# A change to a kernel

A Trainium2 kernel in Tile. Each change is traced through the code before it is run; then its result is given, and at the end why.

## The inputs

From the reference program:

~~~python
D_MODEL = 1024
BATCH = 1
SEQ = 4096
DEPTH = 1
D_MIX = D_MODEL
D_ATTN = D_MIX // 2
D_POOL = D_MIX - D_ATTN
HEAD_DIM = 64
N_Q_HEADS = D_ATTN // HEAD_DIM
N_KV_HEADS = 2
Q_PER_KV = N_Q_HEADS // N_KV_HEADS
D_KV = N_KV_HEADS * HEAD_DIM
WINDOW = 128
BLOCK = 128
N_BUCKETS = 32
MAX_DISTANCE = 128
POOL_WINDOWS = (2, 4, 8, 16)
N_POOL_GROUPS = len(POOL_WINDOWS)
POOL_GROUP = D_POOL // N_POOL_GROUPS
D_IN = 2 * D_ATTN + 2 * D_KV + 2 * D_POOL
EPS = 1e-6
NEG = -1e30
kernel_name = "hymba_bidir_swa_pool_hybrid"
_drawn_inputs = setup_inputs
def setup_inputs(seed: int = 0) -> dict:
    key = jax.random.key(seed)
    ks = jax.random.split(key, 10)
    f32 = jnp.float32
    x = jax.random.normal(ks[0], (BATCH, SEQ, D_MODEL), f32)
    pre_norm_g = 1.0 + 0.05 * jax.random.normal(ks[1], (DEPTH, D_MODEL), f32)
    w_in = jax.random.normal(ks[2], (DEPTH, D_MODEL, D_IN), f32) * D_MODEL ** -0.5
    rel_bias = 0.5 * jax.random.normal(ks[3], (N_BUCKETS, N_Q_HEADS), f32)
    attn_sink = 0.5 * jax.random.normal(ks[4], (DEPTH, N_Q_HEADS), f32)
    pool_w = jax.random.normal(ks[5], (DEPTH, N_POOL_GROUPS, POOL_GROUP, POOL_GROUP), f32) * POOL_GROUP ** -0.5
    pool_scale = 1.0 + 0.1 * jax.random.normal(ks[6], (DEPTH, D_POOL), f32)
    w_out = jax.random.normal(ks[7], (DEPTH, D_MIX, D_MODEL), f32) * D_MIX ** -0.5
    post_norm_g = 1.0 + 0.05 * jax.random.normal(ks[8], (DEPTH, D_MODEL), f32)
    return {"x": x, "pre_norm_g": pre_norm_g, "w_in": w_in, "rel_bias": rel_bias,
            "attn_sink": attn_sink, "pool_w": pool_w, "pool_scale": pool_scale,
            "w_out": w_out, "post_norm_g": post_norm_g}
def setup_inputs(seed=0):
    import zlib
    import numpy as np
    out = dict(_drawn_inputs(seed))
    spreads = {}
    factors = {'attn_sink': 8.0}
    for name, (base, spread) in spreads.items():
        noise = np.random.default_rng([zlib.crc32(name.encode()), seed]).standard_normal(out[name].shape)
        drawn = base * np.exp(spread * noise) if base else spread * noise
        out[name] = __import__('jax').numpy.asarray(drawn.astype(out[name].dtype))
    for name, factor in factors.items():
        out[name] = (out[name] * factor).astype(out[name].dtype)
    return out
~~~

## The kernel

This version passes the check below. Parts that the changes do not touch are left out, as marked.

~~~python
from contextlib import ExitStack
import numpy as np
import concourse.bass as bass
import concourse.tile as tile
from concourse import mybir
from concourse._compat import with_exitstack
F32 = mybir.dt.float32
F16 = mybir.dt.float16
BF16 = mybir.dt.bfloat16
I32 = mybir.dt.int32
AF = mybir.ActivationFunctionType
ALU = mybir.AluOpType
PSUM = bass.MemoryType.PSUM
DRAM = bass.MemoryType.DRAM
P = 128
S = 4096
D = 1024
# ... lines 18 to 20 left out
NB = S // P
# ... lines 22 to 30 left out
B_K, B_V, B_Q = 0, 1, 2
SB = 12
O11, O12, O21, O22, OT1, OT2, OT4, OT3 = range(8)
HK = KT // 2
UT = 2 * P
NU = S // UT
# ... lines 37 to 44 left out
class Steps:
# ... lines 46 to 67 left out
    def run(self):
        n_steps = len(self.steps)
        users = [[] for _ in range(n_steps)]
        open_deps = []
        for n, s in enumerate(self.steps):
# ... lines 73 to 84 left out
        while left:
            best = None
            for e, ns in waiting.items():
                if ns:
                    t = max(free[e], min(ready[n] for n in ns))
                    if best is None or t < best[0]:
# ... lines 91 to 96 left out
            _, us, _, _, _, _, dma = self.steps[n]
# ... lines 98 to 109 left out
        self.begun, self.end = begun, max(free.values())
        for n in sorted(range(n_steps), key=lambda n: (begun[n], n)):
            _, _, _, fn, args, _, _ = self.steps[n]
            fn(*args)
@with_exitstack
def hybrid_layer(ctx: ExitStack, tc, io, out):
    nc = tc.nc
    ctx.enter_context(nc.allow_low_precision("float16 pairs that carry a float32"))
    const = ctx.enter_context(tc.tile_pool(name="const", bufs=1))
    comm = ctx.enter_context(tc.tile_pool(name="comm", bufs=2))
    dram = ctx.enter_context(tc.tile_pool(name="dram", bufs=1, space=DRAM))
    gemm = ctx.enter_context(tc.tile_pool(name="gemm", bufs=1, space=PSUM))
# ... lines 122 to 136 left out
    gaf = const.tile([P, 1], F32, name="gaf")
# ... lines 138 to 152 left out
    x_scr = dram.tile([NU, P, 2, 2, HK, UT], F16, name="x_scr")
    yp_scr = dram.tile([NB, P, 4, P], F32, name="yp_scr")
    ga_scr = dram.tile([NB, P, 4, P], F32, name="ga_scr")
# ... lines 156 to 177 left out
    with ExitStack() as actx:
# ... lines 179 to 208 left out
        for q, places in ((GP, (4, 5, 6, 7, 6, 3, 20, 2)), (UU, (12, 13, 14, 15, 14, 11, 0, 10)),
                          (GA, (16, 17, 18, 19, 18, 8, 1, 9))):
            for op, i in enumerate(places):
# ... lines 212 to 243 left out
        def t_scalar(eng, out, in0, s1, op0, s2=None, op1=None):
            if op1 is None:
                eng.tensor_scalar(out=out, in0=in0, scalar1=s1, scalar2=None, op0=op0)
            else:
                eng.tensor_scalar(out=out, in0=in0, scalar1=s1, scalar2=s2, op0=op0, op1=op1)
# ... lines 249 to 255 left out
        def square(m, i, src):
# ... lines 257 to 265 left out
        x_blk = [io["x"][b * P : (b + 1) * P, :] for b in range(NB)]
# ... lines 267 to 275 left out
        def tok(u):
            return slice(u * UT, u * UT + UT)
# ... lines 278 to 298 left out
        def gain_scale():
            m2 = comm.tile([P, 1], F32, name="m2", tag="m2")
            V.tensor_reduce(out=m2, in_=bc.pop("g"), axis=mybir.AxisListType.X, op=ALU.max)
# ... lines 302 to 314 left out
        def first_sum():
            bc["s"] = spread_tile(2, 1)
            for i in range(2):
                nc.tensor.matmul(
                    bc["s"][:, i : i + 1], xsq[:, 3, 0, i * P : (i + 1) * P], onesf[:, 0:1],
                    start=(i == 0), stop=True, skip_group_check=True,
                )
        def first_eps():
            t_scalar(V, ssq[0][:, 0:2], bc.pop("s"), EPS, ALU.add)
# ... lines 324 to 327 left out
        def spread(m, i):
            nc.tensor.matmul(
                bc[m][:, i * P : (i + 1) * P], rs4[:, i : i + 1].to_broadcast([P, P]), ident,
                start=True, stop=True, skip_group_check=True,
# ... lines 332 to 340 left out
        def norm(m, c, b, ts=slice(0, T)):
# ... lines 342 to 347 left out
        def b_out(m, c, v, u=None):
            x = xb[m % 2][:, :, :, v, c, :]
            return x.rearrange("p u b t -> p b u t") if u is None else x[:, u]
        def b_in(m, c, u=None):
            n = n_view(m, c)
            return n.rearrange("p b (u t) -> p b u t", u=2) if u is None else n[:, :, tok(u)]
# ... lines 354 to 378 left out
        do("POOL", 0.8, -3, first_root, slice(0, 2), r=["mhalf", "ssq0"], w=["rs0"])
        for i, t, k in ((2, xn1, "xn"), (3, NT[:, 2 * D : 3 * D], "ts")):
            ld(-2.5 + 0.1 * i, t, x_blk[i], 0.5, w=[k])
            do("ACT", 1.3, 14 + 0.1 * i, square, 0, i, t, w=[k, f"ssq0.{i}"])
        do("POOL", 1.0, -3, root, 0, slice(2, 4), r=["mhalf", "ssq0.2", "ssq0.3"], w=["rs1"])
# ... lines 384 to 417 left out
        def w_norm(z, group, i, n, b):
            if i == 0:
                n2_t[group] = psa.tile([P, n, P], F32, name=f"n2{group}", tag=f"n2{b}")
            for k in range(KT):
                nc.tensor.matmul(
                    n2_t[group][:, i], ones16, sqt[z][:, k * P : (k + 1) * P], start=(k == 0),
                    stop=(k == KT - 1), skip_group_check=True,
                )
        def w_scale(group, cols):
            scale_pow(sw[:, cols], n2_t.pop(group), 1e-20, W_SCALE)
# ... lines 428 to 431 left out
        def norms(keys, last, views, reads, group, cols):
            n, b = len(views), turn("n2")
            for i, (key, view, r) in enumerate(zip(keys, views, reads)):
# ... lines 435 to 438 left out
            do("DVE", 1.5, last, w_scale, group, cols, r=["gs"], w=[f"n2{b}", f"sw{group}"])
# ... lines 440 to 450 left out
        def pair(q, op, i, scale, key, group):
            src, r, w = raws[q][:, i], quarter_keys(q, i), f"w{slot[q, op]}"
            do("ACT", act(D) + 0.1, key, w_high, q, op, src, scale, r=r + [f"sw{group}"],
               w=[f"{w}h"])
            do("DVE", dve(D), key + 0.1, w_low, q, op, src, scale,
               r=r + [f"sw{group}", f"{w}h"], w=[f"{w}l"])
        def plain_weights(q, scales, groups, keys):
            for i, op in enumerate((A11, A12, A21, A22)):
                pair(q, op, i, scales[i // 2], keys[i], groups[i // 2])
        def sum_weights(q, scale, group, key, step, eng, again=False):
            e = G if eng == "POOL" else V
            us = pool(D) if eng == "POOL" else dve(D)
            a11, a12, a21, a22 = (raws[q][:, i] for i in range(4))
# ... lines 464 to 466 left out
            if again:
                for n, op in enumerate((A11, A12, A22)):
# ... lines 469 to 472 left out
            pair(q, S1, 3, scale, key + 0.5 * step, group)
            add(a21, a11, a21, 0, 2, 2, ALU.subtract, key)
            pair(q, S3, 2, scale, key + 1.5 * step, group)
            add(a11, a22, a11, 3, 0, 0, ALU.subtract, key + step)
            add(a12, a12, a11, 1, 0, 1, ALU.subtract, key + 2 * step)
            pair(q, S2, 0, scale, key + 2.5 * step, group)
            pair(q, S4, 1, scale, key + 3.5 * step, group)
        norms([5, 5], 5, [tile_view(GP, i) for i in (0, 1)], [tile_keys(GP, i) for i in (0, 1)],
              "ga", slice(0, 2))
        norms([13, 13], 13, [tile_view(GP, i) for i in (2, 3)], [tile_keys(GP, i) for i in (2, 3)],
              "gb", slice(2, 4))
        def gp_gates():
            w_gates(cg0, slice(0, 4))
        def gp_flags():
# ... lines 487 to 491 left out
            w_gates(cg[:, 0:4], slice(0, 4))
# ... lines 493 to 495 left out
        plain_weights(GP, (sw[:, 0:1], sw[:, 2:3]), ("ga", "gb"), (9.5, 12.5, 16.0, 17.0))
        bank_t = {}
        y_n = [0]
        def bank(name, tag):
            if tag == "v":
                return psa.tile([P, 2, 2 * P], F32, name=name, tag="v")
            return gemm.tile([P, 2, 2 * P], F32, name=name, tag=f"acc{tag}")
        def mult(b, q, op, x, first, last, ks=range(HK)):
            for k in ks:
                for s in range(2):
                    for wv, xv in ((0, 0), (1, 0), (0, 1)):
                        nc.tensor.matmul(
                            b[:, s], wq[:, slot[q, op], wv, s, k, :], x[:, xv, k, :],
                            start=(first and k + s + wv + xv == 0),
                            stop=(last and k == HK - 1 and xv == 1),
                            skip_group_check=True,
                        )
        def product(bk, tag, q, op, x, first, last, ks=range(HK)):
            if first and ks[0] == 0:
                bank_t[bk] = bank(bk, tag)
            mult(bank_t[bk], q, op, x, first, last, ks)
# ... lines 517 to 524 left out
        def u_place(a, h):
            return ubuf[:, 2 * a : 2 * a + 2, 16 + h * UT : 16 + h * UT + UT]
        def s_place(a, h):
            return sg[:, 2 * a : 2 * a + 2, 8 + h * UT : 8 + h * UT + UT]
# ... lines 529 to 546 left out
        def plain(q, base):
            ops = {(0, 0): A11, (0, 1): A12, (1, 0): A21, (1, 1): A22}
            for n, (a, h) in enumerate(((0, 0), (1, 0), (0, 1), (1, 1))):
                tag = (2, "v", 0, 1)[tag_n[0] % 4]
                tag_n[0] += 1
                bk, bkey = f"plain{q}{a}{h}", f"bank{tag}"
                for kh in range(2):
                    for k in range(HK):
                        op = ops[a, kh]
                        do("PE", 0.66, base + SL * (2 * n + kh) + 0.66 * k, product, bk, tag, q, op,
# ... lines 557 to 559 left out
                if q == GP:
                    do("ACT", act(512) + 0.1, t,
                       lambda a=a, h=h, bk=bk: silu(
                           s_place(a, h), bank_t.pop(bk), a, GP, cg0),
                       r=["gates"], w=[bkey, f"sg{a}{h}"])
                elif q == UU:
                    do("ACT", act(512), t,
                       lambda a=a, h=h, bk=bk: u_scale(u_place(a, h), bank_t.pop(bk)),
                       r=extra[UU], w=[bkey, f"u{a}{h}"])
                else:
                    (i,) = ccs(1)
                    do("ACT", act(512) + 0.1, t,
                       lambda a=a, h=h, bk=bk, i=i: silu(cc[i], bank_t.pop(bk), a, GA),
# ... lines 573 to 577 left out
        def quad(m, q, g):
            base = M1 + SL * 7 * g
            y = g % 2
            Y, X, W = f"bank{y}", "bank2", "bankv"
# ... lines 582 to 585 left out
            def prod(slot, bk, tag, bkey, op, x, xk, first, last):
                for k in range(HK):
                    do("PE", SL / 4, base + SL * (slot + 0.25 * k), product, bk, tag, q, op, x,
                       first, last, range(k, k + 1),
# ... lines 590 to 597 left out
            def done(slot, bk, c, ck, bkey, a, h, final):
                def go():
                    z = bank_t.pop(bk) if final else bank_t[bk]
# ... lines 601 to 631 left out
            if q == UU:
                do("ACT", act(512), base + SL * 9 - EV,
                   lambda: A.activation(u_place(1, 0), bank_t.pop(yb), AF.Copy,
                                        scale=uf),
                   r=extra[q], w=[Y, "u10"])
            elif q == GP:
                do("ACT", act(512) + 0.1, base + SL * 9 - EV,
                   lambda: silu(s_place(1, 0), bank_t.pop(yb), 1, GP),
                   r=extra[q], w=[Y, "sg10"])
            else:
                c, ck = cc[ids[3]], f"cc{ids[3]}"
                do("ACT", act(512) + 0.1, base + SL * 9 - EV,
                   lambda: silu(c, bank_t.pop(yb), 1, GA), r=extra[q], w=[Y, ck])
# ... lines 645 to 700 left out
        norms(range(24, 28), 28, [tile_view(GA, i) for i in range(4)],
              [tile_keys(GA, i) for i in range(4)], "a4", slice(4, 8))
        def ga_flags():
            w_gates(cg[:, 4:8], slice(4, 8))
            t_scalar(V, gaf, sc[:, 4:5], GA_EVAC * H_SCALE, ALU.mult)
# ... lines 706 to 709 left out
        def u_prod(j, half):
            pp = n2_t["up", j, half] = psa.tile(
                [P, 4, P], F32, name=f"wup{j}_{half}", tag=f"wup{half}"
# ... lines 713 to 743 left out
        do("DVE", 1.5, U0 + 18, w_scale, "u4", slice(8, 12), r=["gs"], w=[f"n2{b}", "swu4", "u4"])
# ... lines 745 to 756 left out
        def prepare(m):
            key = start(m) - 55
            b = m % 2
            for i in range(4):
# ... lines 761 to 763 left out
                do("ACT", 1.3, t, square, m, i, xn, w=[k, f"ssq{m % 2}.{i}"])
            do("POOL", 1.0, key + 3, root, m, slice(0, 4), r=[f"ssq{m % 2}.{i}" for i in range(4)] + ["mhalf"],
# ... lines 766 to 786 left out
        def total_scale(name, cols):
            scale_of(sw[:, cols], n2_t.pop(name), 1e-20, W_SCALE)
            t_scalar(V, sc[:, cols], sw[:, cols], gh, ALU.mult)
            V.reciprocal(isc[:, cols], sc[:, cols])
        def wb_steps(j, key):
# ... lines 792 to 796 left out
            if j == B_V:
                norms([key], key + 2, [raw], [[rk]], f"b{j}", slice(si, si + 1))
            else:
                z, b = turn("sq"), turn("n2")
                do("ACT", act(D) + 0.2, key, total_square, z, raw, j, r=[rk], w=[f"sqt{z}", f"tot{j}"])
                do("PE", 0.1, key + 0.5, total_norm, j, slice(j, j + 1), b, r=["onesf", f"tot{j}"],
                   w=[f"n2{b}"])
                do("DVE", 1.3, key + 2, total_scale, j, slice(si, si + 1), r=["gs"],
# ... lines 805 to 858 left out
        def bias_scales():
            t_scalar(V, nsink, row_t["sk"], -1.0, ALU.mult)
            for h in range(NH):
                q = SB + B_Q + h % 4
                hs, qs, ks = slice(h, h + 1), slice(q, q + 1), slice(SB + B_K, SB + B_K + 1)
                tt(V, invc[:, hs], sc[:, qs], sc[:, ks], ALU.mult)
                tt(V, negc[:, hs], isc[:, qs], isc[:, ks], ALU.mult)
# ... lines 866 to 881 left out
        def out_sigma():
            m2 = comm.tile([P, 1], F32, name="m2", tag="m2")
            V.tensor_reduce(out=m2, in_=n2_t.pop("out"), axis=mybir.AxisListType.X, op=ALU.add)
# ... lines 885 to 888 left out
        def out_steps(key):
# ... lines 890 to 901 left out
            do("PE", 0.1, key + 33, total_norm, "out", slice(0, KT), b,
# ... lines 903 to 922 left out
        def wo_steps(k, key):
            w, v, t = RAW[:, 0], RAW[:, 1], RAW[:, 2]
            LO, HI = slice(0, 512), slice(512, D)
# ... lines 926 to 929 left out
            wo_keep(k, 0, O11, key + 2, 0)
# ... lines 931 to 934 left out
            wo_keep(k, 1, O21, key + 8, 1)
# ... lines 936 to 940 left out
            wo_keep(k, 0, OT4, key + 20, 3)
# ... lines 942 to 975 left out
    ps_s = ctx.enter_context(tc.tile_pool(name="ps_s", bufs=1, space=PSUM, reuse_waits="tile"))
    s_t = [ps_s.tile([P, 2, 512], F32, name=f"s{jj}") for jj in range(2)]
    ps_o = ctx.enter_context(tc.tile_pool(name="ps_o", bufs=1, space=PSUM, reuse_waits="tile"))
    wo = {
        o: pb1.tile([P, 2, HK, 512], F16, name=f"wo{o}")
        for o in (O11, O21, O22, OT1, OT2, OT4, OT3)
    }
    wo[O12] = wo[OT4]
    gpost = pb1.tile([P, D], F32, name="gpost")
    RK = 4 * UT
    k_all = pb1.tile([P, 2, RK], F16, name="k_all")
    q_t, v_t = {}, {}
# ... lines 988 to 992 left out
    def split(dst_h, dst_l, acc):
        nc.scalar.mul(dst_h, acc, QKV_EVAC)
        nc.vector.scalar_tensor_tensor(
            out=dst_l, in0=acc, scalar=QKV_EVAC, in1=dst_h, op0=ALU.mult, op1=ALU.subtract
        )
    def project_t(acc, j, x):
        n = 0
        for k in range(KT):
            kh, kt = divmod(k, HK)
            for w, v in ((wb_h, 0), (wb_l, 0), (wb_h, 1)):
                nc.tensor.matmul(
                    acc, w[:, j, k, :], x[:, kh, v, kt, :],
# ... lines 1005 to 1007 left out
    pt, p_t, nm_t, den_t, rd_t, pn_t = {}, {}, {}, {}, {}, {}
    def keys(b):
        return [kb for kb in range(3) if 0 <= b - 1 + kb < NB]
    plan = []
    def due(t, fn, *args):
        plan.append((t, len(plan), fn, args))
    def scores(b, half):
        u, tl = divmod(b, 2)
        tl *= P
        kbs = keys(b)
        nk = len(kbs) * P
        k0 = (b - 1 + kbs[0]) * P % RK
        cut = min(nk, RK - k0)
        segs = [(0, cut, k0)] + ([(cut, nk, 0)] if cut < nk else [])
        seen = [
            (32 * i * (kbs[0] == 0), nk - (96 - 32 * i) * (kbs[-1] == 2)) if b < NB - 2 else (0, nk)
            for i in range(4)
        ]
        for jj in range(2):
            s_ps = s_t[jj]
            for n, (qi, ki) in enumerate(((0, 0), (1, 0), (0, 1))):
                for s0, s1, kc in segs:
                    for hq, (lo, hi) in enumerate(seen):
                        c0, c1 = max(s0, lo), min(s1, hi)
                        for gg in range(2):
                            a = slice(64 * gg, 64 * gg + 64)
                            qs = slice(32 * hq, 32 * hq + 32)
                            nc.tensor.matmul(
                                s_ps[qs, gg, c0:c1],
# ... lines 1037 to 1039 left out
                                skip_group_check=True,
                            )
    def logits(b, half, i):
        kbs = keys(b)
        nk, lo, j0 = len(kbs) * P, kbs[0] * P, 2 * half
        if i == 0:
            nm_t[b, half] = pb.tile([P, 4], F32, name=f"nm{b}_{half}", tag="nm")
            den_t[b, half] = pb.tile([P, 4], F32, name=f"den{b}_{half}", tag="den")
            rd_t[b, half] = pb.tile([P, 4], F32, name=f"rd{b}_{half}", tag="rd")
            p = p_t[b, half] = pb.tile([P, 4, 3 * P + 1], F32, name=f"p{b}_{half}", tag="p")
            nc.gpsimd.tensor_copy(
                p.rearrange("p (g j) k -> p g j k", g=2)[:, :, :, nk],
                nsink.rearrange("p (g j) -> p g j", g=2)[:, :, j0 : j0 + 2],
            )
        jj, gg = divmod(i, 2)
        hh, h = 2 * gg + jj, 4 * gg + j0 + jj
        nc.vector.tensor_tensor_reduce(
            out=p_t[b, half][:, hh, :nk], in0=s_t[jj][:, gg, :nk],
            in1=bias[:, h, lo : lo + nk], scale=negc[:, h : h + 1], scalar=nsink[:, h : h + 1],
            op0=ALU.add, op1=ALU.min, accum_out=nm_t[b, half][:, hh : hh + 1],
        )
    def exps(b, half, i):
        nk = len(keys(b)) * P
        jj, gg = divmod(i, 2)
        hh = 2 * gg + jj
        p = p_t[b, half]
        nc.scalar.activation(
            p[:, hh, : nk + 1], p[:, hh, : nk + 1], AF.Exp, bias=nm_t[b, half][:, hh : hh + 1],
            scale=-1.0, accum_out=den_t[b, half][:, hh : hh + 1],
        )
    def denominators(b, half):
        den = den_t.pop((b, half))
        nc.vector.tensor_scalar(
            out=den, in0=den, scalar1=1.0 / P_SCALE, scalar2=None, op0=ALU.mult
        )
        nc.vector.reciprocal(rd_t[b, half], den)
    def prob_view(b, half):
        nk = len(keys(b)) * P
        return pn_t[b, half][:, : 8 * nk].rearrange("p (v h k) -> p v h k", v=2, h=4)
    def probs(b, half, i):
        nk = len(keys(b)) * P
        if i == 0:
            pn_t[b, half] = pb.tile(
                [P, 2 * 4 * 3 * P], F16, name=f"pn{b}_{half}", tag="pn", bufs=PN_BUFS
            )
        nc.scalar.activation(
            prob_view(b, half)[:, 0, i], p_t[b, half][:, i, :nk], AF.Copy,
            scale=rd_t[b, half][:, i : i + 1],
        )
    def rests(b, half, i):
        nk = len(keys(b)) * P
        pn4 = prob_view(b, half)
        nc.vector.scalar_tensor_tensor(
            out=pn4[:, 1, i], in0=p_t[b, half][:, i, :nk], scalar=rd_t[b, half][:, i : i + 1],
            in1=pn4[:, 0, i], op0=ALU.mult, op1=ALU.subtract,
        )
    def turn(b, half):
        kbs = keys(b)
        t = pb.tile([P, 2 * 4 * 3, P], F16, name=f"pt{b}_{half}", tag="pt", bufs=PT_BUFS)
        t4 = t[:, : 8 * len(kbs), :]
        nc.sync.dma_start(t4, pn_t[b, half][:, : 8 * len(kbs) * P], transpose=True)
        pt[b, half] = t4.rearrange("p (v g j k) q -> p v g j k q", v=2, g=2, j=2)
    def softmax(b, half, t):
        for i in range(4):
            due(t + 0.1 + 0.67 * i, logits, b, half, i)
            due(t + 0.8 + 0.8 * i, exps, b, half, i)
            due(t + 4.5 + 0.6 * i, probs, b, half, i)
            due(t + 5.1 + 0.62 * i, rests, b, half, i)
        due(t + 4.3, denominators, b, half)
        due(t + 7.8, turn, b, half)
    kv_t = {}
    def proj_k(u, i):
        kv_t[u] = gemm.tile([P, 2, UT], F32, name=f"kv{u}", tag=f"acc{i}")
        project_t(kv_t[u][:, 0], B_K, x_half(u))
    def proj_v(u):
        x = x_half(u)
        av = kv_t[u][:, 1].rearrange("p (b d) -> p b d", b=2)
        for i in range(2):
            n = 0
            for k in range(KT):
                kh, kt = divmod(k, HK)
                for v, w in ((0, wb_h), (0, wb_l), (1, wb_h)):
                    nc.tensor.matmul(
                        av[:, i], x[:, kh, v, kt, i * P : (i + 1) * P], w[:, B_V, k, :],
                        start=(n == 0), stop=(n == 3 * KT - 1),
                    )
                    n += 1
    def keep_k(u):
        ts = slice(u * UT % RK, u * UT % RK + UT)
        split(k_all[:, 0, ts], k_all[:, 1, ts], kv_t[u][:, 0])
    def keep_v(u):
# ... lines 1131 to 1138 stand in the diff
        q_t[u, half] = pb.tile([P, 2, 2, UT], F16, name=f"q{u}_{half}", tag=f"q{half}", bufs=1)
        split(q_t[u, half][:, 0], q_t[u, half][:, 1], kv_t.pop((u, half)))
    ga_t, o_t = {}, {}
# ... lines 1142 to 1169 stand in the diff
        return spare[tile][:, start : start + n]
    def spare32(tile, i):
        return spare16(tile, 2 * D * i, 2 * D).bitcast(F32)
    def high(u, name, f):
        if u:
            tag = {"12": "s1", "22": "s3"}.get(name, name)
            y = pb.tile([P, 4, 2, P], F16, name=f"y{name}_{u}", tag=f"y{tag}", bufs=1)
        else:
            n = 1024 * ("22", "12", "11", "21").index(name)
            y = spare16("l", 2048 + n, 1024).rearrange("p (k v t) -> p k v t", k=4, v=2)
        y_t[u, name] = y
        nc.scalar.copy(y[:, :, 0], f(u))
    def low(u, name, f, eng=nc.gpsimd):
        y = y_t[u, name]
        eng.tensor_tensor(out=y[:, :, 1], in0=f(u), in1=y[:, :, 0], op=ALU.subtract)
    def pair(t, u, name, f):
        due(t, high, u, name, f)
        due(t + 0.65, low, u, name, f)
    def a11(u):
        return at[2 * u + 1]
    def a21(u):
        return at[2 * u]
    def a12(u):
        return yf[u, 1]
    def a22(u):
        return yf[u, 0]
    def a_s1(u):
        return yf[u, 2]
    def pool_in(u, i):
        yf[u, i] = pb.tile([P, 4, P], F32, name=f"yf{i}_{u}", tag=f"yf{i}", bufs=1)
        nc.sync.dma_start(yf[u, i], yp_scr[2 * u + i])
    def sum1(u):
        yf[u, 2] = pb.tile([P, 4, P], F32, name=f"s1_{u}", tag="s1", bufs=1)
        nc.vector.tensor_tensor(out=yf[u, 2], in0=a21(u), in1=a22(u), op=ALU.add)
    def sum3(u):
        nc.vector.tensor_tensor(out=a21(u), in0=a21(u), in1=a11(u), op=ALU.subtract)
    def sum2(u):
        nc.vector.tensor_tensor(out=a11(u), in0=a_s1(u), in1=a11(u), op=ALU.subtract)
    def sum4(u):
        nc.gpsimd.tensor_tensor(out=a12(u), in0=a12(u), in1=a11(u), op=ALU.subtract)
    def sums(u, t):
        due(t, sum1, u)
        due(t + 0.05, sum3, u)
        due(t + 0.1, sum2, u)
        pair(t + 1.4, u, "s2", a11)
        pair(t + 10.0, u, "s3", a21)
        pair(t + 10.6, u, "s1", a_s1)
        due(t + 5.0, sum4, u)
        pair(t + 11.3, u, "s4", a12)
    LO, HI = slice(0, 512), slice(512, D)
    last_z = {}
    def last_product(i, name, o, c, first):
        if first:
            n = {(1, 0): 0, (1, 1): 2, (0, 0): 1}.get((i, c))
            last_z[i, c] = (
                gemm.tile([P, 512], F32, name=f"z{i}{c}", tag=f"acc{n}") if n is not None
                else s_t[0][:, 0]
            )
        y = y_t[0, name]
        n = 0
        for k in range(HK):
            for yi, wi in ((0, 0), (0, 1), (1, 0)):
                nc.tensor.matmul(
                    last_z[i, c], y[:, k, yi, :], wo[o][:, wi, k, :],
                    start=(first and n == 0), stop=(not first and n == 3 * HK - 1),
                    skip_group_check=True,
                )
                n += 1
    def last_gain(i, c):
        cs = (LO, HI)[c]
        nc.vector.tensor_tensor(
            out=mo_t[0][i][:, cs], in0=last_z[i, c], in1=gpost[:, cs], op=ALU.mult
        )
    def last_square(i, c):
        junk = pb.tile([P, 512], BF16, name=f"jkz{i}{c}", tag="junk", bufs=1)
        nc.scalar.activation(
            junk, last_z[i, c], AF.Square, scale=2.0**-5,
            accum_out=ss_t[0][:, 2 * i + c : 2 * i + c + 1],
        )
    def product(u, name, o, tag, acc=None):
        y = y_t.pop((u, name))
        if acc is None:
            z_t[u, tag] = gemm.tile([P, 512], F32, name=f"m{name}_{u}", tag=f"acc{tag}")
        n = 0
        for k in range(HK):
            for yi, wi in ((0, 0), (0, 1), (1, 0)):
                nc.tensor.matmul(
                    z_t[u, tag], y[:, k, yi, :], wo[o][:, wi, k, :],
                    start=(n == 0 and acc is None), stop=(n == 3 * HK - 1),
                    skip_group_check=True,
                )
                n += 1
    def open_unit(u):
        if u > 1:
            mo_t[u] = [
                pb.tile([P, D], F32, name=f"mo{u}_{i}", tag=f"mo{i}", bufs=1) for i in range(2)
            ]
        else:
            mo_t[u] = [spare32("x", 2 * u + i) for i in range(2)]
        ss_t[u] = pb.tile([P, 4], F32, name=f"ss{u}", tag="ss")
    def begin(u):
        open_unit(u)
        nc.scalar.copy(mo_t[u][0][:, HI], z_t[u, 0])
    def square(u, i, c, bank=None):
        junk = pb.tile([P, 512], BF16, name=f"jkb{u}_{i}{c}", tag="junk", bufs=1)
        src = mo_t[u][i][:, (LO, HI)[c]] if bank is None else z_t[u, bank]
        nc.scalar.activation(
            junk, src, AF.Square, scale=2.0**-5, accum_out=ss_t[u][:, 2 * i + c : 2 * i + c + 1]
        )
    def gain11(u):
        nc.vector.tensor_tensor(
            out=mo_t[u][0][:, LO], in0=z_t[u, 0], in1=gpost[:, LO], op=ALU.mult
        )
    def gain(u, i, cs, eng=nc.gpsimd):
        mo = mo_t[u][i][:, cs]
        eng.tensor_tensor(out=mo, in0=mo, in1=gpost[:, cs], op=ALU.mult)
    def add(u, dst, src, bank):
        (i, c), (k, e) = dst, src
        mo = mo_t[u]
        nc.vector.tensor_tensor(out=mo[i][:, c], in0=z_t[u, bank], in1=mo[k][:, e], op=ALU.add)
    def load_xr(u, i):
        b = 2 * u + 1 - i
        if u > 1:
            xr_t[b] = pb.tile([P, D], F32, name=f"xr{b}", tag=f"xr{i}", bufs=1)
        else:
            xr_t[b] = spare32("h", b - 1) if b else spare32("l", 0)
        nc.sync.dma_start(xr_t[b], io["x"][b * P : (b + 1) * P, :])
    def mean(u, i):
        ss = ss_t[u]
        ms = pb.tile([P, 1], F32, name=f"ms{u}_{i}", tag="ms")
        nc.vector.tensor_scalar(
            out=ms, in0=ss[:, 2 * i : 2 * i + 1], scalar1=ss[:, 2 * i + 1 : 2 * i + 2],
            scalar2=epss, op0=ALU.add, op1=ALU.add,
        )
        rs_t[u, i] = pb.tile([P, 1], F32, name=f"rs{u}_{i}", tag="rs")
        nc.gpsimd.tensor_tensor(out=rs_t[u, i], in0=ms, in1=mhalf, op=ALU.pow)
    def residual(u, i, cs):
        xr = xr_t[2 * u + 1 - i][:, cs]
        nc.vector.scalar_tensor_tensor(
            out=xr, in0=mo_t[u][i][:, cs], scalar=rs_t[u, i], in1=xr, op0=ALU.mult, op1=ALU.add
        )
    def store(u, i, cs):
        b = 2 * u + 1 - i
        nc.sync.dma_start(out[b * P : (b + 1) * P, cs], xr_t[b][:, cs])
    def load_wo(o):
        nc.sync.dma_start(wo[o], w_scr[o])
    def load_gain():
        nc.sync.dma_start(
            gpost, io["g_post"].rearrange("(o a) -> o a", o=1).to_broadcast([P, D])
        )
    now = [0.0]
    dummy = pb1.tile([P, 1], F32, name="dummy")
    def pe(us, fn, *args):
        due(now[0], fn, *args)
        now[0] += us
        return now[0]
    free = [0.0, 0.0]
    def visit(b, half):
        now[0] = max(now[0], free[0])
        t = max(pe(1.1, scores, b, half), free[1])
        softmax(b, half, t)
        free[:] = t + 2.9, t + 7.9
    def do_kv(u, i=2, late=0.0):
        pe(2.6, proj_k, u, i)
# ... lines 1334 to 1343 stand in the diff
        else:
            sums(b // 2, t + 0.7)
    M = 2.6
    def mix_p1(u):
        due(pe(M, product, u, "11", O11, 0) - 2.0, begin, u)
    def mix_p4(u):
        pe(M, product, u, "22", OT4, 2)
    def mix_p2(u):
        t = pe(M, product, u, "12", O21, 0, True)
        due(t, square, u, 0, 0, 0)
        due(t + 0.1, gain11, u)
    def mix_p6(u):
        due(pe(M, product, u, "s2", OT2, 1), add, u, (0, HI), (0, HI), 1)
    def mix_p7(u):
        t = pe(M, product, u, "s3", OT3, 0)
        due(t - 2.0, add, u, (1, HI), (0, HI), 0)
        due(t - 1.9, add, u, (1, LO), (1, HI), 2)
        due(t + 1.4, square, u, 1, 0)
        due(t + 2.0, gain, u, 1, LO)
    def mix_p5(u):
        t = pe(M, product, u, "s1", OT1, 1)
        due(t, add, u, (1, HI), (1, HI), 1)
        due(t + 0.7, square, u, 1, 1)
        due(t + 1.4, gain, u, 1, HI)
        finish(u, 1, t + 4.0)
    def mix_p3(u):
        t = pe(M, product, u, "s4", O22, 1, True)
        due(t, add, u, (0, HI), (0, HI), 1)
        due(t + 0.7, square, u, 0, 1)
        due(t + 1.4, gain, u, 0, HI)
        finish(u, 0, t + 4.0)
    def finish(u, i, t):
        due(t, mean, u, i)
        due(t + 2.0, residual, u, i, slice(0, D))
        due(t + 3.4, store, u, i, slice(0, D))
    u = NU - 1
    for o in (OT4, O11, O21, OT2):
        due(0.0, load_wo, o)
    due(0.1, load_gain)
    due(0.1, pool_in, u, 0)
    due(0.1, pool_in, u, 1)
    do_kv(u)
    due(now[0] + 1.0, lambda: nc.scalar.activation(dummy, mhalf, AF.Exp))
    do_q(u, 0)
    now[0] += 1.0
    for b in reversed(range(2, NB)):
        u = b // 2
        t0 = now[0]
        due(t0 + 10.0, load_ga, b)
        if b % 2 == 0 and 0 < b < NB - 2:
            due(t0 + 9.0, load_xr, u + 1, 1)
# ... lines 1395 to 1401 stand in the diff
            do_kv(u - 1, 2, 2.5)
            now[0] += 3.0
        elif b == NB - 3:
# ... lines 1405 to 1411 stand in the diff
            do_kv(u - 1, 1)
            mix_p2(u + 1)
            mix_p6(u + 1)
# ... lines 1415 to 1435 stand in the diff
        if b % 2 and b < NB - 1:
            due(now[0] - 1.0, pool_in, u, 0)
            due(now[0] + 2.0, pool_in, u, 1)
        if b % 2 and 1 < b < NB - 3:
            pair(t0 + 8.1, u + 1, "22", a22)
            pair(t0 + 8.7, u + 1, "12", a12)
        elif b == NB - 2:
            pair(t0 + 13.6, u, "22", a22)
            pair(t0 + 14.0, u, "12", a12)
    z = now[0]
    V, G = nc.vector, nc.gpsimd
    def at_(t, fn, *args):
        due(z + t, fn, *args)
    def soft(b, half, tl, te, td, tp, tr, tt):
        for i in range(4):
            at_(tl + 0.62 * i, logits, b, half, i)
            at_(te + 0.65 * i, exps, b, half, i)
            at_(tp + 0.55 * i, probs, b, half, i)
            at_(tr + 0.62 * i, rests, b, half, i)
        at_(td, denominators, b, half)
        at_(tt, turn, b, half)
    def cast(th, tw, u, name, f, eng):
        at_(th, high, u, name, f)
        at_(tw, low, u, name, f, eng)
    def ending(u, i, tm, tr, split=False):
        at_(tm, mean, u, i)
        for n, cs in enumerate((LO, HI) if split else (slice(0, D),)):
            at_(tr + 0.7 * n, residual, u, i, cs)
            at_(tr + 1.3 + 0.7 * n, store, u, i, cs)
    at_(0.0, scores, 1, 0)
    at_(1.1, product, 2, "s3", OT3, 0)
# ... lines 1467 to 1488 stand in the diff
    at_(53.7, last_product, 1, "21", O12, 1, False)
    soft(1, 0, 2.4, 3.1, 7.1, 7.5, 7.6, 10.3)
    soft(1, 1, 16.5, 17.2, 20.6, 21.0, 21.1, 23.6)
    soft(0, 0, 24.9, 25.6, 29.4, 29.5, 29.7, 31.7)
    soft(0, 1, 31.6, 32.3, 36.5, 36.7, 36.8, 38.8)
    at_(4.8, add, 2, (1, HI), (0, HI), 0)
    at_(5.5, add, 2, (1, LO), (1, HI), 2)
    at_(6.2, add, 2, (1, HI), (1, HI), 1)
    at_(7.0, square, 2, 1, 0)
    at_(9.9, square, 2, 1, 1)
    at_(11.5, add, 2, (0, HI), (0, HI), 1)
    at_(12.3, square, 2, 0, 1)
    at_(11.1, gain, 2, 1, LO, V)
    at_(11.8, gain, 2, 1, HI, V)
    ending(2, 1, 10.9, 12.5)
    at_(38.7, gain, 2, 0, HI, V)
    ending(2, 0, 13.8, 39.4)
    cast(5.8, 6.4, 1, "22", a22, G)
    cast(6.4, 10.2, 1, "12", a12, G)
    at_(9.0, begin, 1)
    at_(13.7, gate, 2)
    at_(14.4, sum1, 1)
    at_(15.1, sum3, 1)
    at_(15.8, sum2, 1)
# ... lines 1513 to 1520 stand in the diff
    at_(27.0, add, 1, (1, HI), (0, HI), 0)
    at_(27.7, add, 1, (1, LO), (1, HI), 2)
    at_(28.5, square, 1, 1, 0)
    at_(28.6, add, 1, (1, HI), (1, HI), 1)
    at_(31.2, square, 1, 1, 1)
    at_(36.5, add, 1, (0, HI), (0, HI), 1)
    at_(37.7, square, 1, 0, 1)
    at_(40.7, gain, 1, 1, LO, V)
    at_(41.4, gain, 1, 1, HI, V)
    ending(1, 1, 40.0, 42.1)
    at_(43.4, gain, 1, 0, HI, V)
    ending(1, 0, 40.1, 44.1)
    cast(24.7, 26.1, 0, "22", a22, G)
    cast(34.6, 35.0, 0, "12", a12, G)
    at_(33.9, gate, 1)
    cast(34.5, 35.6, 0, "11", a11, V)
    at_(45.9, gate, 0)
    cast(46.7, 47.3, 0, "21", a21, V)
    at_(30.0, open_unit, 0)
    for i, t in ((0, 48.5), (1, 53.7)):
        for c in range(2):
            at_(t + 2.6 * c - 0.09, last_square, i, c)
            at_(t + 2.6 * c - 0.05, last_gain, i, c)
        ending(0, i, t + 2.53, t + 5.0, True)
    at_(0.5, load_xr, 1, 1)
    at_(0.6, load_xr, 1, 0)
    at_(5.0, load_ga, 1)
    at_(10.4, load_xr, 0, 1)
    at_(10.5, load_xr, 0, 0)
    at_(16.0, load_ga, 0)
    at_(16.6, pool_in, 0, 0)
    at_(17.4, load_wo, O12)
    at_(27.0, pool_in, 0, 1)
    E = mybir.EngineType
    with tc.manual_schedule(engines={E.PE, E.DVE, E.Activation, E.Pool, E.SP}):
        for t, n, fn, args in sorted(plan, key=lambda s: s[:2]):
            fn(*args)
def math_sqrt(v):
    return float(v) ** 0.5
def _bucket_table():
    rel = np.arange(512) - 255
    n = np.abs(rel)
    nf = np.maximum(n, 1).astype(np.float32)
    large = 8 + (
        np.log(nf / np.float32(8)).astype(np.float32) / np.float32(np.log(16.0)) * np.float32(8)
    ).astype(np.int32)
    b = np.where(rel > 0, 16, 0) + np.where(n < 8, n, np.minimum(large, 15))
    return (np.arange(32)[:, None] == b[None, :]).astype(np.float32)
def _edge_table():
    t = np.concatenate([np.arange(8), np.arange(S - 8, S)])
    rows = []
    for w in (2, 4, 8, 16):
        left, right = w // 2, w - 1 - w // 2
        rows.append(w / (np.minimum(t + right + 1, S) - np.maximum(t - left, 0)))
    return np.asarray(rows, np.float32)
def kernel(x, pre_norm_g, w_in, rel_bias, attn_sink, pool_w, pool_scale, w_out, post_norm_g):
    import concourse.bacc as bacc
    from concourse.bass_utils import run_bass_kernel_spmd
    x2 = np.asarray(x).reshape(S, D)
    w = np.asarray(w_in).reshape(D, 2304)
    wo = np.asarray(w_out).reshape(D, D)
    def tiles(cols, n):
        return np.ascontiguousarray(cols.reshape(KT, P, n, P).transpose(2, 1, 0, 3))
    ga = w[:, 768:1280].reshape(D, 2, 4, 64).transpose(0, 2, 1, 3).reshape(D, 512)
    wq = w[:, :512].reshape(D, 2, 4, 64).transpose(0, 2, 1, 3).reshape(D, 512)
    wo_a = wo[:512].reshape(2, 4, 64, D).transpose(1, 0, 2, 3).reshape(512, D)
    key = np.arange(3 * P)[None, :] - P - np.arange(P)[:, None]
    arrays = {
        "x": np.ascontiguousarray(x2),
        "xT": np.ascontiguousarray(x2.T),
        "g_pre": np.ascontiguousarray(np.asarray(pre_norm_g).reshape(KT, P).T),
        "ident": np.eye(P, dtype=np.float32),
        "w_a": np.concatenate([tiles(w[:, 1792:2304], 4), tiles(ga, 4)], axis=0),
        "w_uT": np.ascontiguousarray(w[:, 1280:1792].T.reshape(4, P, D)),
        "w_b": tiles(np.concatenate([w[:, 512:640], w[:, 640:768], wq], axis=1), 6),
        "rel_bias": np.ascontiguousarray(np.asarray(rel_bias)),
        "sink": np.ascontiguousarray(np.asarray(attn_sink).reshape(NH)),
        "pool_w": np.ascontiguousarray(np.asarray(pool_w).reshape(4, P, P)),
        "pool_scale": np.ascontiguousarray(np.asarray(pool_scale).reshape(4, P).T),
        "w_out": np.concatenate([wo_a, wo[512:]], axis=0).reshape(KT, P, D),
# ... lines 1601 to 1617 left out
~~~

## The check

Each version is built for the chip and then run in the instruction-level simulator with its race detector on. The run must end, and the outputs must be finite and agree with the reference within bounds. A version can fail by a data race, a semaphore race, a deadlock, NaN or inf, wrong values, a read of memory that it has not written, or a refusal by the build. The simulator fills memory that was never written with NaN and refuses most reads of bytes that still belong to an earlier tile. Tile gives a tile its slot at its first write; tiles of one tag take their slots in the order in which the code first writes them, while other ready work may be reordered; a deadlock over slots is found when the kernel is built.

## Change 1, to the kernel above

~~~diff
--- before.py
+++ after.py
@@ -1131,8 +1131,8 @@
         v = pb.tile([P, 2, 2, P], F16, name=f"vv{u}", tag="v", bufs=3)
         split(v[:, 0], v[:, 1], kv_t.pop(u)[:, 1].rearrange("p (b d) -> p b d", b=2))
         v_t[u] = v
-    def proj_q(u, half):
-        kv_t[u, half] = gemm.tile([P, 2, UT], F32, name=f"aq{u}_{half}", tag=f"acc{half}")
+    def proj_q(u, half, bank):
+        kv_t[u, half] = gemm.tile([P, 2, UT], F32, name=f"aq{u}_{half}", tag=f"acc{bank}")
         for jj in range(2):
             project_t(kv_t[u, half][:, jj], B_Q + 2 * half + jj, x_half(u))
     def keep_q(u, half):
@@ -1142,28 +1142,51 @@
     def load_ga(b):
         ga_t[b] = pb.tile([P, 4, P], F32, name=f"gb{b}", tag="gb")
         nc.sync.dma_start(ga_t[b], ga_scr[b])
-    def values(b):
+    def values(b, bank):
         kbs = keys(b)
-        o_ps = o_t[b] = ps_o.tile([P, 4, P], F32, name=f"o{b}", tag="o")
-        last = 3 * len(kbs) - 1
+        if bank is None:
+            other = s_t[1][:, 0]
+        else:
+            other = gemm.tile([P, 512], F32, name=f"p{b}", tag=f"acc{bank}")
+        o_t[b] = [
+            ps_o.tile([P, 2, P], F32, name=f"o{b}", tag="o"),
+            other[:, : 2 * P].rearrange("p (j q) -> p j q", j=2),
+        ]
+        terms = ((0, 0), (1, 0), (0, 1))
+        FULL, LOW, TOP = slice(0, P), slice(0, P // 2), slice(P // 2, P)
+        def part(half, kb, ks, qs, vi, pi, start=False, stop=False):
+            ku, kt = divmod(b - 1 + kb, 2)
+            for g in range(2):
+                a = slice(64 * g, 64 * g + 64)
+                nc.tensor.matmul(
+                    o_t[b][half][a, :, qs], v_t[ku][ks, vi, kt, a],
+                    pt[b, half][ks, pi, g, :, kb - kbs[0], qs], start=start, stop=stop,
+                    skip_group_check=True,
+                )
         for half in range(2):
-            n = 0
-            for i, kb in enumerate(kbs):
-                ku, kt = divmod(b - 1 + kb, 2)
-                v = v_t[ku]
-                for vi, pi in ((0, 0), (1, 0), (0, 1)):
-                    for g in range(2):
-                        a = slice(64 * g, 64 * g + 64)
-                        nc.tensor.matmul(
-                            o_ps[a, 2 * half : 2 * half + 2], v[:, vi, kt, a],
-                            pt[b, half][:, pi, g, :, i, :], start=(n == 0), stop=(n == last),
-                        )
-                    n += 1
+            for n, (vi, pi) in enumerate(terms):
+                part(half, 1, FULL, FULL, vi, pi, start=(n == 0))
+            if 0 in kbs:
+                for vi, pi in terms:
+                    part(half, 0, FULL, LOW, vi, pi)
+            if 2 in kbs:
+                for vi, pi in terms:
+                    part(half, 2, FULL, TOP, vi, pi)
+        for half in range(2):
+            for n, (vi, pi) in enumerate(terms):
+                if 2 in kbs:
+                    part(half, 2, LOW, LOW, vi, pi, stop=(n == 2))
+                if 0 in kbs:
+                    part(1 - half, 0, TOP, TOP, vi, pi, stop=(n == 2))
     def gate(b):
         at[b] = pb.tile([P, 4, P], F32, name=f"at{b}", tag="at")
-        nc.vector.scalar_tensor_tensor(
-            out=at[b], in0=o_t.pop(b), scalar=gaf, in1=ga_t.pop(b), op0=ALU.mult, op1=ALU.mult
-        )
+        o, ga = o_t.pop(b), ga_t.pop(b)
+        for half in range(2):
+            hs = slice(2 * half, 2 * half + 2)
+            nc.vector.scalar_tensor_tensor(
+                out=at[b][:, hs], in0=o[half], scalar=gaf, in1=ga[:, hs],
+                op0=ALU.mult, op1=ALU.mult,
+            )
     at, yf, y_t, mo_t, z_t, ss_t, xr_t, rs_t = {}, {}, {}, {}, {}, {}, {}, {}
     spare = {"x": XB1, "h": XB0, "l": XT0}
     def spare16(tile, start, n):
@@ -1334,10 +1357,10 @@
         t = pe(2.8, proj_v, u)
         due(t + late, keep_k, u)
         due(t + late + 0.5, keep_v, u)
-    def do_q(u, half, late=0.0):
-        due(pe(5.3, proj_q, u, half) - half + late, keep_q, u, half)
-    def attend(b):
-        t = pe(2.1, values, b)
+    def do_q(u, half, late=0.0, bank=1):
+        due(pe(5.3, proj_q, u, half, bank) - half + late, keep_q, u, half)
+    def attend(b, bank):
+        t = pe(2.0, values, b, bank)
         due(t, gate, b)
         if b % 2:
             pair(t + 0.8, b // 2, "11", a11)
@@ -1395,7 +1418,7 @@
             due(t0 + 9.0, load_xr, u + 1, 0)
         visit(b, 0)
         if b == NB - 1:
-            do_q(u, 1, 2.8)
+            do_q(u, 1, 2.8, 0)
             due(now[0] + 0.1, load_x, u - 2)
             now[0] += 2.5
             visit(b, 1)
@@ -1405,7 +1428,7 @@
             due(free[1], load_wo, OT3)
             mix_p4(u + 1)
             mix_p1(u + 1)
-            attend(b + 1)
+            attend(b + 1, 1)
             visit(b, 1)
             due(free[1], load_wo, OT1)
             due(free[1] + 8.0, load_wo, O22)
@@ -1415,21 +1438,21 @@
         elif b % 2:
             mix_p3(u + 2)
             do_kv(u - 1)
-            attend(b + 1)
+            attend(b + 1, 0)
             visit(b, 1)
+            mix_p4(u + 1)
             mix_p1(u + 1)
-            mix_p4(u + 1)
+            mix_p6(u + 1)
             mix_p2(u + 1)
-            mix_p6(u + 1)
         else:
             do_q(u - 1, 0, 2.0 * (b == NB - 2))
             if b < NB - 2:
-                attend(b + 1)
+                attend(b + 1, 0)
             visit(b, 1)
-            do_q(u - 1, 1, 2.0 * (b == NB - 2))
+            do_q(u - 1, 1, 2.0 * (b == NB - 2), int(b < NB - 2))
             due(now[0] + 2.1, load_x, u - 3)
             if b == NB - 2:
-                attend(b + 1)
+                attend(b + 1, 1)
             elif b > 2:
                 mix_p7(u + 1)
                 mix_p5(u + 1)
@@ -1467,22 +1490,22 @@
     at_(3.7, product, 2, "s1", OT1, 1)
     at_(6.3, product, 1, "11", O11, 0)
     at_(8.9, product, 2, "s4", O22, 1, True)
-    at_(11.5, values, 2)
+    at_(11.5, values, 2, 2)
     at_(13.6, scores, 1, 1)
-    at_(14.7, product, 1, "22", OT4, 2)
-    at_(17.3, product, 1, "12", O21, 0, True)
+    at_(14.7, product, 1, "12", O21, 0, True)
+    at_(17.3, product, 1, "22", OT4, 2)
     at_(19.9, scores, 0, 0)
     at_(20.8, product, 1, "s2", OT2, 1)
     at_(23.4, product, 1, "s3", OT3, 0)
     at_(26.0, product, 1, "s1", OT1, 1)
     at_(28.6, scores, 0, 1)
     at_(29.5, last_product, 1, "22", O21, 0, True)
-    at_(32.1, values, 1)
+    at_(32.1, values, 1, 2)
     at_(34.2, product, 1, "s4", O22, 1, True)
     at_(36.8, last_product, 1, "22", O22, 1, True)
     at_(39.4, last_product, 0, "12", O21, 0, True)
     at_(42.0, last_product, 0, "12", O22, 1, True)
-    at_(44.6, values, 0)
+    at_(44.6, values, 0, None)
     at_(45.9, last_product, 0, "11", O11, 0, False)
     at_(48.5, last_product, 0, "11", O12, 1, False)
     at_(51.1, last_product, 1, "21", O11, 0, False)
@@ -1513,8 +1536,8 @@
     at_(16.55, sum4, 1)
     cast(16.6, 18.9, 1, "s2", a11, V)
     cast(18.0, 18.1, 1, "s3", a21, G)
-    at_(19.9, gain11, 1)
-    at_(20.4, square, 1, 0, 0, 0)
+    at_(17.4, gain11, 1)
+    at_(17.8, square, 1, 0, 0, 0)
     cast(23.5, 24.2, 1, "s1", a_s1, V)
     at_(23.45, add, 1, (0, HI), (0, HI), 1)
     cast(24.8, 25.0, 1, "s4", a12, G)
~~~

### Trace

1. Hunks in order.
- `proj_q` takes a `bank`; its tag becomes `acc{bank}`.
- `values(b, bank)`: half 0 goes to an `o` tile [P,2,P], half 1 to a new `gemm` tile `acc{bank}` or to `s_t[1][:, 0]`. Block 1 is multiplied in full; blocks 0 and 2 are split by key half and query half.
- `gate` reads two PSUM sources.
- `do_q` defaults to `bank=1`; `attend` passes a bank.
- Main loop: new banks, and the order p4, p1, p6, p2 for odd b.
- Tail: `values` on acc2, acc2, None; "12" and "22" of unit 1 swapped; `gain11` and `square` moved to 17.4 and 17.8.

2. Are the skipped parts zero? The key offset is `key = arange(3P) - P - arange(P)`, window 128. For kb=0, key k, query q: offset k−128−q, visible when k ≥ q. Queries LOW (0..63) take FULL keys. Queries TOP see only k ≥ 64, so (TOP, TOP) covers them. For kb=2: offset k+128−q ≤ 128 gives k ≤ q. Queries TOP take FULL keys, queries LOW see only k ≤ 63, so (LOW, LOW) covers them. This agrees with `seen`: query strip i starts at 32i for kb=0 and ends at nk−(96−32i). The mask table lines are left out; the omitted terms lie outside the window.

3. Does each half get every term? In the last loop, half=0 issues (0, kb2, LOW) and (1, kb0, TOP); half=1 issues (1, kb2, LOW) and (0, kb0, TOP). All four appear, three terms each. The index `kb - kbs[0]`: b=0 has kbs [1,2], giving 0 and 1; b=31 has [0,1], giving 0 and 1; a middle b gives 0, 1, 2. These equal the old `i`. Shapes: lhsT [K,64], rhs [K,2,q], output [64,2,q]; both operands start at partition 0 or both at 64, and the output at 64g, which fits the tile-position rule.

4. Written-bits. `start=(n == 0)` fires for g=0 (quadrants 0,1) and g=1 (quadrants 2,3), each over all 256 columns. The Trainium skill, "PSUM — Partial Sum Buffer", says the first matmul clears only its bank and the quadrants it writes, so g=1 leaves g=0 intact. The halves sit in different banks, and all later parts add onto set bits. `stop` comes several times, with `skip_group_check=True`; the last flag has no effect on the chip.

5. Row tiles. The same page warns that two row tiles must not write one bank at once. In the last loop LOW (rows 0..63) and TOP (rows 64..127) alternate. For half=0: LOW writes `o[0]`, TOP writes `o[1]`, three rounds, so different banks. For half=1: LOW writes `o[1]`, TOP writes `o[0]`. At the boundary the sequence is: LOW→o0 g0, g1; TOP→o1 g0, g1; LOW→o1 g0, g1; TOP→o0 g0, g1.

6. Is that boundary a collision? The last TOP writes of half=0 are (o1, partitions 0..63) and (o1, partitions 64..127), on rows 64..127. The next instruction is LOW, rows 0..63, into o1 partitions 0..63. That is a different row tile into the same bank and the same quadrants as TOP g0, two instructions earlier. Between them stands only TOP g1, tile (64,64), which is a third array tile; no full-row matmul separates them. The Trainium skill, "TensorE: Matmul & The Clock Gate", says matmuls on distinct tiles run concurrently, about 4 ns apart; start and end order do not exclude overlap. Tile gives two TensorE instructions queue order only, which does not cover different row tiles in one bank. The columns are disjoint (queries 64..127 against 0..63), but a collision goes by bank and quadrant. Likewise LOW→o0 g0 of round 2 and TOP→o0 g0 of the next loop are four instructions apart with no wait. No line in `part` adds a semaphore.

7. Which blocks reach it? It needs both 0 and 2 in `kbs`. b=31 has only TOP parts (o1 three times, then o0), b=0 only LOW parts: one row tile each. b=30 down to 1 have both. The first case is `values(30, 1)` from `attend(b + 1, 1)` at b=29.

8. Slot acc0 and acc1, even b in the middle. acc1: q half 0, released by `keep_q` at t; `visit` and `values` (acc0) follow; then q half 1, released by `keep_q` at t−1; then `mix_p5`. acc0: last reader of the earlier tile is `gain11` at 0.1 after p2 ends; `proj_q` (5.3) precedes `values`; `gate` follows at its end, well before `mix_p7`. Each release is planned ahead of the next first write, so no cycle.

9. Odd b. acc1: p3, `add` at its end, next user p6 much later. acc2: kv, `keep_v` at t+0.5, then 2.0 of `values` before p4. acc0: p7 readers at t−2.0, `values`, `gate`, then p4 before p1. Data: `begin` at p1 start+0.6 writes `mo[0][HI]`; p6's `add` comes later. p2 accumulates on `z_t[u, 0]` after `begin` has read it; p6 uses tag 1 and does not disturb it.

10. First blocks. b=31: q0 on acc1, q1 on acc0, kv on acc2. b=30: q0 acc1 with `keep_q` at t+2.0; `visit` takes at least 1.1; q1 on acc0 (`int(False)`); `values(31, 1)` on acc1 comes 5.3 later. b=29: `values(30, 1)`, `gate`, `visit` (1.1), then `do_kv(u - 1, 1)` on acc1. Its `keep_v` at t+0.5 precedes p6, since p2 lies between. Some lines of this branch are left out.

11. Tail. acc2: "22" of unit 2 is read at 5.5; `values` 2 at 11.5, `gate` 13.7; "22" at 17.3, read at 27.7; `values` 1 at 32.1, `gate` 33.9; `last_z[1,1]` at 36.8. acc0: "11" 6.3, `begin` 9.0, "12" 14.7, readers 17.4 and 17.8, "s3" 23.4. The casts of "12" (6.4, 10.2) precede 14.7. `values(0, None)` at 44.6 writes `s_t[1][:, 0]`, last read by `logits` at about 33.5; `last_z[0,1]` uses `s_t[0]`, another tile. `gate` at 45.9 reads it.

12. `gate`: one PSUM input, `in1` and `gaf` in SBUF at partition 0; `hs` matches the old columns `2 * half : 2 * half + 2`. No new PSUM tag is added, and `p{b}` as a name differs from `p{b}_{half}`.

13. Weighing. Coverage, written-bits and slot order close. The open fault is step 6: the switch of `1 - half` puts a TOP-row write and a LOW-row write into the same bank and quadrants with only one other tile between them, in every block from 30 to 1. The interleave was made to keep row tiles in separate banks, and does so everywhere but at that boundary. Whether the detector treats the matmul between as ordering is not stated, so a pass remains possible. The forecast is a PSUM bank conflict at `values(30, 1)`.

Verdict before the run: it fails with a data race (chance of passing: 42 in 100).

### Result

The version failed with a data race.

~~~text
PsumBankConflict: PSUM bank conflict (core 0): PE WRITE(p30_6780) and the earlier PE WRITE(p30_6780) both use PSUM bank 2, partitions 0-31, and nothing orders them: the earlier instruction is PE instruction #9856 and engine PE is only synchronized with PE instructions through #9618. PSUM collision: two Tensor Engine matmuls from different row tiles (stationary operands at SBUF partitions 64 and 0, tiling mode 64x64) write the same PSUM bank quadrant (partitions 0-63 and 0-63) without ordering. The PE array runs different row tiles of one tiling mode concurrently; on trn2 this is NRT error 1004 (PSUM_COLLISION) at 4 or more fp32 columns per matmul and silently wrong sums at 1-2 columns.
Prior Instruction I-6828 :  PE Matmult out=[dt.float32@p30_6780_set+64:[[512, 64], [128, 2], [1, 64]]] in=[dt.float16@pt30_1_6748_set+198208:[[3072, 64], [384, 2], [1, 64]], dt.float16@vv14_6381_set+32896:[[512, 64], [1, 64]]] start_tensor_calc=False stop_tensor_calc=True tile_size=(64, 64) tile_position=(64, 0) ldweights=False 
Current Instruction I-6830 :  PE Matmult out=[dt.float32@p30_6780_set:[[512, 64], [128, 2], [1, 64]]] in=[dt.float16@pt30_1_6748_set+256:[[3072, 64], [384, 2], [1, 64]], dt.float16@vv15_6096_set+128:[[512, 64], [1, 64]]] start_tensor_calc=False stop_tensor_calc=False tile_size=(64, 64) tile_position=(0, 0) ldweights=False 
~~~

## Trying a fix

Step 6 found it: I-6828 is TOP for `part(1, 0, ...)`-style output in `p30`, tile position (64, 0), and I-6830 is the first LOW write of half 1, position (0, 0), both in bank 2 partitions 0-31. Banks must be divided by query half, so each bank meets one row tile.

~~~diff
--- before.py
+++ after.py
@@ -1150,40 +1150,40 @@
             other = gemm.tile([P, 512], F32, name=f"p{b}", tag=f"acc{bank}")
         o_t[b] = [
-            ps_o.tile([P, 2, P], F32, name=f"o{b}", tag="o"),
-            other[:, : 2 * P].rearrange("p (j q) -> p j q", j=2),
+            ps_o.tile([P, 4, P // 2], F32, name=f"o{b}", tag="o"),
+            other[:, : 2 * P].rearrange("p (j q) -> p j q", j=4),
         ]
         terms = ((0, 0), (1, 0), (0, 1))
         FULL, LOW, TOP = slice(0, P), slice(0, P // 2), slice(P // 2, P)
-        def part(half, kb, ks, qs, vi, pi, start=False, stop=False):
+        def part(half, kb, ks, side, vi, pi, start=False, stop=False):
+            qs = (LOW, TOP)[side]
             ku, kt = divmod(b - 1 + kb, 2)
             for g in range(2):
                 a = slice(64 * g, 64 * g + 64)
                 nc.tensor.matmul(
-                    o_t[b][half][a, :, qs], v_t[ku][ks, vi, kt, a],
+                    o_t[b][side][a, 2 * half : 2 * half + 2, :], v_t[ku][ks, vi, kt, a],
                     pt[b, half][ks, pi, g, :, kb - kbs[0], qs], start=start, stop=stop,
                     skip_group_check=True,
                 )
         for half in range(2):
-            for n, (vi, pi) in enumerate(terms):
-                part(half, 1, FULL, FULL, vi, pi, start=(n == 0))
-            if 0 in kbs:
-                for vi, pi in terms:
-                    part(half, 0, FULL, LOW, vi, pi)
-            if 2 in kbs:
-                for vi, pi in terms:
-                    part(half, 2, FULL, TOP, vi, pi)
+            for side in range(2):
+                for n, (vi, pi) in enumerate(terms):
+                    part(half, 1, FULL, side, vi, pi, start=(half == 0 and n == 0))
+            for side, kb in ((0, 0), (1, 2)):
+                if kb in kbs:
+                    for n, (vi, pi) in enumerate(terms):
+                        part(half, kb, FULL, side, vi, pi, stop=(n == 2 and 2 - kb not in kbs))
         for half in range(2):
             for n, (vi, pi) in enumerate(terms):
                 if 2 in kbs:
-                    part(half, 2, LOW, LOW, vi, pi, stop=(n == 2))
+                    part(half, 2, LOW, 0, vi, pi, stop=(n == 2))
                 if 0 in kbs:
-                    part(1 - half, 0, TOP, TOP, vi, pi, stop=(n == 2))
+                    part(half, 0, TOP, 1, vi, pi, stop=(n == 2))
     def gate(b):
         at[b] = pb.tile([P, 4, P], F32, name=f"at{b}", tag="at")
         o, ga = o_t.pop(b), ga_t.pop(b)
-        for half in range(2):
-            hs = slice(2 * half, 2 * half + 2)
+        for side in range(2):
+            qs = slice(side * (P // 2), (side + 1) * (P // 2))
             nc.vector.scalar_tensor_tensor(
-                out=at[b][:, hs], in0=o[half], scalar=gaf, in1=ga[:, hs],
+                out=at[b][:, :, qs], in0=o[side], scalar=gaf, in1=ga[:, :, qs],
                 op0=ALU.mult, op1=ALU.mult,
             )
~~~

Bank 0 of the pair now holds queries 0..63 of all eight heads and gets only FULL and LOW rows; the other holds queries 64..127 and gets only FULL and TOP. Each is still 256 columns. Both head halves share a bank, so only half 0 starts it; half 1 finds cleared bits and overwrites disjoint columns. Block 1 takes 24 matmuls instead of 12. The remaining risk is a later slot or timing fault in the changed order, hidden until now. Chance of passing: 83 in 100.

The patched version passed the check.

The run confirms that the patched version passes; it was not run on a chip. The patch cures the fault: LOW rows write only `o`, TOP rows only `other`. The skipped terms, banks and reordering stay; the cost is 12 more matmuls for `kb` 1 in each `values` than in change 1. "Banks must be divided by query half" is too strong: a wait between the writes would also order them. No run tested the `stop` flags alone.

## Why change 1 failed

The rule that decides is in the message and in the Trainium skill, "PSUM — Partial Sum Buffer": different row tiles of one tiling mode must not write one bank and quadrant unsynchronised. Disjoint columns do not help. The kernel before the change contracted `v[:, vi, kt, a]` over all 128 rows, so it had no 64-row tiles here.

A chip would be harmed too: these matmuls write 2 × 64 = 128 columns, and the page reports error 1004 from 4 columns up (not run on a chip).

The trace in hindsight. Step 6 decided it, and step 7 named `values(30, 1)`.

One count in step 6 is false: "four instructions apart" for LOW→o0 g0 and TOP→o0 g0. Even from the last round the order LOW o0 g0, g1, TOP o1 g0, g1, LOW o1 g0, g1, TOP o0 g0 makes it six. That second pair was not reported; the patched version does not have it, since TOP never writes `o`.

Step 13's doubt is settled: the matmul in between does not order the pair. Step 2 rested on left-out lines (the mask); the patched version skips the same terms and passed. Step 11's "about 33.5" is false for `s_t[1][:, 0]`: `logits` with `i` = 2 reads it last, at 31.6 + 2 × 0.62 = 32.84, and the call at 33.46 reads `s_t[1][:, 1]`. Both come before 44.6, so its conclusion stands. Step 10's "Some lines of this branch are left out" is false: the kernel listing and the hunk at line 1405 together print the whole b=29 branch.

To carry over. When matmuls are split into contractions of fewer than 128 rows on different row tiles of one tiling mode, list bank, quadrant and row tile for each instruction across loop boundaries as well as within a trip. Each quadrant of a PSUM bank should be written by one such row tile only, or a wait or an explicit drain must stand between the writes of two.
